# Tail of the mixture-of-experts phase: split load of the final weight unit, activation-table switches, and the closing RMS norm on the scalar and vector engines

A Trainium2 kernel in raw Bass, reviewed for correctness before it was run.

## The reference

~~~python
import jax, jax.numpy as jnp
from jax import lax
import numpy as np
D_MODEL = 1024
BATCH = 1
SEQ = 256
DEPTH = 2
D_MIX = D_MODEL
D_POOL = D_MIX // 2
POOL_WINDOWS = (2, 4, 8, 16)
N_POOL_GROUPS = len(POOL_WINDOWS)
POOL_GROUP_DIM = D_POOL // N_POOL_GROUPS
D_ATTN = D_MIX - D_POOL
NA_HEAD_DIM = 32
NA_HEADS = D_ATTN // NA_HEAD_DIM
D_IN = D_POOL + 3 * D_ATTN
GRID_W = 64
NA_KH_MAX = 8
NA_KW = 16
D_FF = 4 * D_MODEL
N_EXPERTS = 8
TOP_K = 2
D_FF_EXPERT = (7 * D_MODEL) // 2
MOE_BLOCK = 256
RMS_EPS = 1e-6
N_DENSE = (DEPTH + 1) // 2
N_MOE = DEPTH // 2
kernel_name = 'hybrid_pool_natten_moe_encoder'
def rmsnorm(x, g):
    xf = x.astype(jnp.float32)
    y = xf * lax.rsqrt(jnp.mean(xf * xf, axis=-1, keepdims=True) + RMS_EPS)
    return (y * g.astype(jnp.float32)).astype(x.dtype)
def pool_mixer(u, pool_w, pool_scale):
    S = u.shape[1]
    uf = u.astype(jnp.float32)
    cs = jnp.concatenate([jnp.zeros_like(uf[:, :1]), jnp.cumsum(uf, axis=1)], axis=1)
    t = np.arange(S)
    outs = []
    for g, w in enumerate(POOL_WINDOWS):
        c_lo, c_hi = g * POOL_GROUP_DIM, (g + 1) * POOL_GROUP_DIM
        lo = np.clip(t - w // 2, 0, S)
        hi = np.clip(t + w - w // 2, 0, S)
        csg = cs[:, :, c_lo:c_hi]
        win_mean = (csg[:, hi] - csg[:, lo]) / (hi - lo).astype(np.float32)[None, :, None]
        delta = (win_mean - uf[:, :, c_lo:c_hi]).astype(u.dtype)
        outs.append(jnp.einsum('bsc,cd->bsd', delta, pool_w[g]))
    return jnp.concatenate(outs, axis=-1) * pool_scale
def neighbourhood_attention(q, k, v, rpb):
    B, S = q.shape[0], q.shape[1]
    rows = S // GRID_W
    kh = min(NA_KH_MAX, rows)
    qg = (q * (NA_HEAD_DIM ** -0.5)).reshape(B, rows, GRID_W, NA_HEADS, NA_HEAD_DIM)
    kg = k.reshape(B, rows, GRID_W, NA_HEADS, NA_HEAD_DIM)
    vg = v.reshape(B, rows, GRID_W, NA_HEADS, NA_HEAD_DIM)
    cols = np.arange(GRID_W)
    c0 = np.clip(cols - NA_KW // 2, 0, GRID_W - NA_KW)
    col_idx = c0[:, None] + np.arange(NA_KW)[None, :]
    dc = col_idx - cols[:, None] + (NA_KW - 1)
    def one_row(r):
        r0 = jnp.clip(r - kh // 2, 0, rows - kh)
        k_rows = lax.dynamic_slice_in_dim(kg, r0, kh, axis=1)
        v_rows = lax.dynamic_slice_in_dim(vg, r0, kh, axis=1)
        k_nb = k_rows[:, :, col_idx]
        v_nb = v_rows[:, :, col_idx]
        q_row = lax.dynamic_index_in_dim(qg, r, axis=1, keepdims=False)
        s = jnp.einsum('bchd,bicjhd->bhcij', q_row, k_nb, preferred_element_type=jnp.float32)
        dr = r0 + jnp.arange(kh) - r + (NA_KH_MAX - 1)
        bias = rpb[:, dr[:, None, None], dc[None, :, :]]
        s = s + jnp.transpose(bias, (0, 2, 1, 3)).astype(jnp.float32)[None]
        p = jax.nn.softmax(s.reshape(B, NA_HEADS, GRID_W, kh * NA_KW), axis=-1)
        p = p.reshape(B, NA_HEADS, GRID_W, kh, NA_KW).astype(v.dtype)
        return jnp.einsum('bhcij,bicjhd->bchd', p, v_nb)
    out = lax.map(one_row, jnp.arange(rows))
    return jnp.transpose(out, (1, 0, 2, 3, 4)).reshape(B, S, D_ATTN)
def swiglu(x, wg, wu, wd):
    a = jnp.einsum('bsd,df->bsf', x, wg)
    b = jnp.einsum('bsd,df->bsf', x, wu)
    return jnp.einsum('bsf,fd->bsd', jax.nn.silu(a) * b, wd)
def moe_swiglu(h, w_router, w_gate, w_up, w_down):
    B, S, D = h.shape
    T = B * S
    xt = h.reshape(T, D)
    logits = jnp.einsum('td,de->te', xt, w_router, preferred_element_type=jnp.float32)
    top_logit, top_idx = lax.top_k(logits, TOP_K)
    gates = jax.nn.softmax(top_logit, axis=-1)
    A = T * TOP_K
    e_flat = top_idx.reshape(A)
    g_flat = gates.reshape(A)
    tok_flat = jnp.repeat(jnp.arange(T, dtype=jnp.int32), TOP_K)
    order = jnp.argsort(e_flat)
    e_sorted = e_flat[order]
    counts = jnp.bincount(e_flat, length=N_EXPERTS)
    padded = (counts + MOE_BLOCK - 1) // MOE_BLOCK * MOE_BLOCK
    start = jnp.cumsum(counts) - counts
    pad_end = jnp.cumsum(padded)
    pad_start = pad_end - padded
    dest = pad_start[e_sorted] + (jnp.arange(A) - start[e_sorted])
    n_blocks = (A + MOE_BLOCK - 1) // MOE_BLOCK + N_EXPERTS
    n_rows = n_blocks * MOE_BLOCK
    row_tok = jnp.zeros((n_rows,), jnp.int32).at[dest].set(tok_flat[order])
    row_gate = jnp.zeros((n_rows,), jnp.float32).at[dest].set(g_flat[order])
    block_expert = jnp.minimum(
        jnp.searchsorted(pad_end, jnp.arange(n_blocks) * MOE_BLOCK, side='right'), N_EXPERTS - 1)
    def run_block(args):
        tok, gate, e = args
        xb = xt[tok]
        a = xb @ w_gate[e]
        b = xb @ w_up[e]
        y = (jax.nn.silu(a) * b) @ w_down[e]
        return y * gate[:, None].astype(y.dtype)
    ys = lax.map(run_block, (row_tok.reshape(n_blocks, MOE_BLOCK),
                             row_gate.reshape(n_blocks, MOE_BLOCK), block_expert))
    out = jnp.zeros((T, D), h.dtype).at[row_tok].add(ys.reshape(n_rows, D).astype(h.dtype))
    return out.reshape(B, S, D)
def setup_inputs(seed: int = 0) -> dict:
    key = jax.random.key(seed)
    ks = jax.random.split(key, 17)
    f32 = jnp.float32
    def nrm(k, shape, scale):
        return jax.random.normal(k, shape, f32) * scale
    def gain(k, shape):
        return 1.0 + 0.05 * jax.random.normal(k, shape, f32)
    return {
        'x': nrm(ks[0], (BATCH, SEQ, D_MODEL), 1.0),
        'mix_norm_pre': gain(ks[1], (DEPTH, D_MODEL)),
        'mix_norm_post': gain(ks[2], (DEPTH, D_MODEL)),
        'ffn_norm_pre': gain(ks[3], (DEPTH, D_MODEL)),
        'ffn_norm_post': gain(ks[4], (DEPTH, D_MODEL)),
        'w_in': nrm(ks[5], (DEPTH, D_MODEL, D_IN), D_MODEL ** -0.5),
        'pool_w': nrm(ks[6], (DEPTH, N_POOL_GROUPS, POOL_GROUP_DIM, POOL_GROUP_DIM), POOL_GROUP_DIM ** -0.5),
        'pool_scale': gain(ks[7], (DEPTH, D_POOL)),
        'na_rpb': nrm(ks[8], (DEPTH, NA_HEADS, 2 * NA_KH_MAX - 1, 2 * NA_KW - 1), 0.1),
        'w_out': nrm(ks[9], (DEPTH, D_MIX, D_MODEL), D_MIX ** -0.5),
        'dense_w_gate': nrm(ks[10], (N_DENSE, D_MODEL, D_FF), D_MODEL ** -0.5),
        'dense_w_up': nrm(ks[11], (N_DENSE, D_MODEL, D_FF), D_MODEL ** -0.5),
        'dense_w_down': nrm(ks[12], (N_DENSE, D_FF, D_MODEL), D_FF ** -0.5),
        'moe_router': nrm(ks[13], (N_MOE, D_MODEL, N_EXPERTS), D_MODEL ** -0.5),
        'moe_w_gate': nrm(ks[14], (N_MOE, N_EXPERTS, D_MODEL, D_FF_EXPERT), D_MODEL ** -0.5),
        'moe_w_up': nrm(ks[15], (N_MOE, N_EXPERTS, D_MODEL, D_FF_EXPERT), D_MODEL ** -0.5),
        'moe_w_down': nrm(ks[16], (N_MOE, N_EXPERTS, D_FF_EXPERT, D_MODEL), D_FF_EXPERT ** -0.5),
    }
def reference(x, mix_norm_pre, mix_norm_post, ffn_norm_pre, ffn_norm_post, w_in, pool_w,
              pool_scale, na_rpb, w_out, dense_w_gate, dense_w_up, dense_w_down,
              moe_router, moe_w_gate, moe_w_up, moe_w_down):
    B, S, _ = x.shape
    h = x
    for layer in range(DEPTH):
        hn = rmsnorm(h, mix_norm_pre[layer])
        proj = jnp.einsum('bsd,de->bse', hn, w_in[layer])
        u = proj[..., :D_POOL]
        q = proj[..., D_POOL:D_POOL + D_ATTN].reshape(B, S, NA_HEADS, NA_HEAD_DIM)
        k = proj[..., D_POOL + D_ATTN:D_POOL + 2 * D_ATTN].reshape(B, S, NA_HEADS, NA_HEAD_DIM)
        v = proj[..., D_POOL + 2 * D_ATTN:].reshape(B, S, NA_HEADS, NA_HEAD_DIM)
        y_pool = pool_mixer(u, pool_w[layer], pool_scale[layer])
        y_na = neighbourhood_attention(q, k, v, na_rpb[layer])
        mix = jnp.einsum('bse,ed->bsd', jnp.concatenate([y_pool, y_na], axis=-1), w_out[layer])
        h = h + rmsnorm(mix, mix_norm_post[layer])
        hn = rmsnorm(h, ffn_norm_pre[layer])
        j = layer // 2
        if layer % 2 == 0:
            f = swiglu(hn, dense_w_gate[j], dense_w_up[j], dense_w_down[j])
        else:
            f = moe_swiglu(hn, moe_router[j], moe_w_gate[j], moe_w_up[j], moe_w_down[j])
        h = h + rmsnorm(f, ffn_norm_post[layer])
    return h
_drawn_inputs = setup_inputs
def setup_inputs(seed=0):
    import zlib
    import numpy as np
    out = dict(_drawn_inputs(seed))
    spreads = {}
    factors = {}
    for name, (base, spread) in spreads.items():
        noise = np.random.default_rng([zlib.crc32(name.encode()), seed]).standard_normal(out[name].shape)
        drawn = base * np.exp(spread * noise) if base else spread * noise
        out[name] = __import__('jax').numpy.asarray(drawn.astype(out[name].dtype))
    for name, factor in factors.items():
        out[name] = (out[name] * factor).astype(out[name].dtype)
    return out
~~~

## The kernel before

This version passed the check below.

Parts that the change does not touch are left out, as marked.

~~~python
from contextlib import ExitStack
import concourse.bass as bass
from concourse import mybir
from concourse.alu_op_type import AluOpType as ALU
ACT = mybir.ActivationFunctionType
AX = mybir.AxisListType
F32 = mybir.dt.float32
F32R = mybir.dt.float32r
I32 = mybir.dt.int32
P = 128
D = 1024
DT = D // P
S = 256
NT = S // P
DEPTH = 2
C4 = 512
C2 = 256
HEADS = 16
HD = 32
ROWS, COLS = 4, 64
QC = 32
WIN = 40
WIN0 = 24
KWIN = 16
RPB_H, RPB_R = 15 * 31, 31
SEEN = 3 * RPB_R + (WIN - 1) + 8 + 1
WORDS = -(-4 * 4 * SEEN // 32) * 32
RW = 3 * RPB_H + SEEN
MASKED = -1e30
EPS = 1e-6
POOL_PAD = 8
FE = 3584
DBLOCKS = 4096 // C4
NE = 8
CAP = 96
PAIR = 64
ITEM_CAP = (CAP, PAIR, CAP, CAP, PAIR, CAP, CAP, PAIR)
ITEM_RANK = (0, 5, 1, 2, 6, 3, 4, 7)
EXTRA = 5
ITEMS = NE + EXTRA
FH = FE // 2
FJ = FH // 4
DJ = D // 4
FT = FH // P
Q = 32
TG = CAP // Q
GROUPS = 8
RING = 3
STAGE = 3
MIX_LOADS = 6
DENSE_LOADS = 3 * DBLOCKS
MOE0 = 2 * MIX_LOADS + DENSE_LOADS
EARLY_UNITS = (8, 16)
UNIT = FE
SLOTS = 12
H_SLOT = 11
EXTRA_SLOTS = 8
def ffn_order(blocks):
    order = [("gate", 0), ("up", 0)]
    for b in range(1, blocks):
        order += [("gate", b), ("down", b - 1), ("up", b)]
    return order + [("down", blocks - 1)]
DENSE = ffn_order(DBLOCKS)
FILL_ENGINE = (0, 1, 0, 0, 0, 1, 0, 1)
FILLS = (FILL_ENGINE.count(0), FILL_ENGINE.count(1))
UNITS = 3 * DT
EXTRA_TURNS = UNITS // EXTRA_SLOTS
HALF_UNITS = DT // 2
BANKS = 2 * TG
PARTS = BANKS - 1
N_UNITS = NE * UNITS
SLOT_OF = [n % SLOTS for n in range(N_UNITS - 1)] + [0]
assert N_UNITS % SLOTS == 0 and H_SLOT not in SLOT_OF[N_UNITS - SLOTS + H_SLOT:]
LOADS = [SLOT_OF[:n].count(SLOT_OF[n]) + 1 for n in range(N_UNITS)]
TAKEN = [max([m for m in range(n) if SLOT_OF[m] == SLOT_OF[n]], default=-1) for n in range(N_UNITS)]
assert UNITS % EXTRA_SLOTS == 0 and HALF_UNITS * UNIT == FT * D
K_ID, K_TRI, K_ONE = 0, P, 2 * P
K_IOTA = 3 * P
K_MASK = K_IOTA + P
K_EDGE = K_MASK + 2 * WIN
K_LT = K_EDGE + 64
K_KEY = K_LT + 64
K_RANK = K_KEY + NE
K_EID = K_RANK + NE
K_CAP = K_EID + NE
K_ZERO = K_CAP + NE
K_EPS = K_ZERO + 2
K_SUM = K_EPS + 1
K_ALL = K_SUM + NE
def mixing_first_load(layer):
    return layer * (MIX_LOADS + DENSE_LOADS)
def hybrid_encoder(nc, x, mix_pre, mix_post, ffn_pre, ffn_post, w_in, pool_w, pool_scale, rpb,
                   w_out, d_gate, d_up, d_down, router, e_gate, e_up, e_down, consts, out):
    with ExitStack() as ctx:
        def sem(name):
            return ctx.enter_context(nc.semaphore(name))
# ... lines 97 to 108 left out
        addr = {}
        early = sb("early", [P, len(EARLY_UNITS) * UNIT])
        ring = [sb("ring0", [P, 8 * C4])]
        bias = sb("bias", [P, HEADS * 2 * ROWS * WIN])
# ... lines 113 to 121 left out
        pt23 = sb("pt23", [P, 2, D])
        sb("gap", [P, (addr["early"] + 4 * UNIT * H_SLOT - plan_top[0]) // 4])
        h = sb("h", [P, NT, D])
        gpost = sb("gpost", [P, D])
        router_sb = sb("router_sb", [P, DT, Q])
        rows = sb("rows", [8, P])
        cols = sb("cols", [P, 8])
        sb("spare", [P, (addr["early"] + 4 * UNIT * SLOTS - plan_top[0]) // 4])
        hs = sb("hs", [P, NT, D])
        hT_hi = sb("hT_hi", [P, DT, S], F32R)
# ... lines 132 to 174 left out
        spread = sb("spread", [P, NT, TG, P], over="gpre")
        units = [sb(f"unit{k}", [P, UNIT], over="early", skip=4 * UNIT * k) for k in range(SLOTS)]
        ident = cst[:, K_ID:K_ID + P]
        tri = cst[:, K_TRI:K_TRI + P]
# ... lines 179 to 218 left out
        def rows_first(seq):
            j = seq % (MIX_LOADS + DENSE_LOADS)
            return 4 <= j < MIX_LOADS or (j >= MIX_LOADS and DENSE[j - MIX_LOADS][0] == "down")
        psum = ctx.enter_context(nc.psum_tensor("psum", [P, 8 * C4], F32))
        pa, pb, pc, pd = (psum[:, 2 * C4 * n:2 * C4 * (n + 1)] for n in range(4))
        half_landed = [sem(f"half_landed{i}") for i in range(2)]
        w_landed = [sem(f"w_landed{i}") for i in range(RING)]
        unit_landed = [sem(f"unit_landed{i}") for i in range(SLOTS)]
        unit_done = sem("unit_done")
        hi_ready = sem("hi_ready")
# ... lines 229 to 270 left out
        rms_post = sem("rms_post")
        gained = sem("gained")
        bank_done = sem("bank_done")
        sum_ready = sem("sum_ready")
# ... lines 275 to 290 left out
        count_done = sem("count_done")
        slots_ready = sem("slots_ready")
        order_ready = sem("order_ready")
        items_ready = sem("items_ready")
        plan_ready = sem("plan_ready")
        cur_ready = sem("cur_ready")
        pick_ready = sem("pick_ready")
        pickw_ready = sem("pickw_ready")
        gate_done = sem("gate_done")
        up_done = sem("up_done")
        gather_done = sem("gather_done")
        x_ready = sem("x_ready")
        spread_tp = sem("spread_tp")
        spread_ready = sem("spread_ready")
        silu_done = sem("silu_done")
        product_done = sem("product_done")
        e_ready = sem("e_ready")
        y_act = sem("y_act")
        comb_done = sem("comb_done")
        facc_done = sem("facc_done")
        out_landed = sem("out_landed")
        h_parked = sem("h_parked")
        h_back = sem("h_back")
        gpost_back = sem("gpost_back")
        def wait_fill(eng, layer, f):
            n = FILL_ENGINE[f]
            eng.wait_ge((fill_act, fill_dve)[n], FILLS[n] * layer + FILL_ENGINE[:f + 1].count(n))
        def word_buffer(layer, quarter):
            return rwords[quarter % 2] if layer else words0[quarter]
        def load_rwords(eng, layer, quarter):
            n = 4 * layer + quarter
            first = layer * HEADS * RPB_H + 4 * quarter * RPB_H + 7 * RPB_R + RPB_R // 2 - 8
            if layer:
                eng.wait_ge(bias_part, 2 * (n - 1))
            for r in range(ROWS):
                at = first - RPB_R * r - (QC - 1)
                dst = word_buffer(layer, quarter)[QC * r:QC * (r + 1), :]
                if layer:
                    src = bass.AP(rpb.tensor, at, [[1, QC], [1, RW]])
                else:
                    src = bass.AP(rpb.tensor, at, [[1, QC], [RPB_H, 4], [1, SEEN]])
                    dst = dst.rearrange("p (h n) -> p h n", h=4)
                eng.dma_start(dst, src).then_inc(rwords_landed[layer][quarter], 16)
# ... lines 334 to 347 left out
        MH = 2 * MOE0
# ... lines 349 to 358 left out
        def count_step(half, s, groups):
            return 1 if groups == TG or half == s == 0 else 2
        def unit_slot(i, u):
            return SLOT_OF[i * UNITS + u] if isinstance(i, int) else u % EXTRA_SLOTS
        def unit_loads(i, u):
            if isinstance(i, int):
                return LOADS[i * UNITS + u]
            return (i - NE) * EXTRA_TURNS + (SLOT_OF.count(u % EXTRA_SLOTS) + u // EXTRA_SLOTS + 1)
        def ends(i):
# ... lines 368 to 379 left out
        def _(sp):
# ... lines 381 to 397 left out
                if seq == 2:
                    load_rwords(sp, 0, 2)
                    load_rwords(sp, 0, 3)
            def by_tile(w):
                return w.rearrange("(t p) n -> p t n", p=P)
            def load_mixing(layer):
                s0 = mixing_first_load(layer)
                wi, wo = by_tile(w_in[layer]), by_tile(w_out[layer])
                for j, c in enumerate((1, 2, 3, 0)):
                    load(s0 + j, wi[:, :, c * C4:(c + 1) * C4], DT)
                load(s0 + 4, wo[:, 4:8, :], 4)
                load(s0 + 5, wo[:, 0:4, :], 4)
            def load_unit(i, expert, u):
                part, v = u // DT, u % DT
                if part == 2:
                    src = e_down[0, expert].rearrange("e (h p t) n -> p (e h) (t n)", h=2, p=P)
                    at = v % HALF_UNITS * UNIT
                    src = src[:, v // HALF_UNITS, at:at + UNIT]
                else:
                    src = (e_gate, e_up)[part][0, expert].rearrange("e (t p) n -> p (e t) n", p=P)[:, v, :]
                slot = unit_slot(i, u)
                sp.dma_start(units[slot][:, :], src).then_inc(unit_landed[slot], 16)
            zeroth = slice(0, 1)
            load_mixing(0)
            for j, (what, b) in enumerate(DENSE):
                cut = slice(b * C4, (b + 1) * C4)
                if what == "down":
                    load(MIX_LOADS + j, by_tile(d_down[0, cut]), 4)
                else:
                    w = d_gate if what == "gate" else d_up
                    load(MIX_LOADS + j, by_tile(w[0])[:, :, cut], DT)
                if j in EARLY_UNITS:
                    load_unit(0, zeroth, EARLY_UNITS.index(j))
            load_mixing(1)
            sp.wait_ge(half_done, MH - 4)
            load_unit(0, zeroth, 2)
            sp.wait_ge(scored, GROUPS * DEPTH)
            load_unit(0, zeroth, 3)
            load_unit(0, zeroth, 4)
            sp.wait_ge(pv_done, GROUPS * DEPTH)
            sp.wait_ge(half_done, MH - 2)
            load_unit(0, zeroth, 5)
            sp.wait_ge(half_done, MH)
# ... lines 441 to 448 left out
            load_unit(0, zeroth, 11)
            for u in range(SLOTS, UNITS):
                sp.wait_ge(unit_done, TAKEN[u] + 1)
                load_unit(0, zeroth, u)
            sp.wait_ge(order_ready, 1)
            for i in range(1, NE):
                expert = bass.ds(sp.value_load(order[0:1, i:i + 1], min_val=0, max_val=NE - 1), 1)
                for u in range(UNITS):
                    sp.wait_ge(unit_done, TAKEN[i * UNITS + u] + 1)
                    load_unit(i, expert, u)
            sp.wait_ge(unit_done, max(n for n in range(N_UNITS) if SLOT_OF[n] == H_SLOT) + 1)
            sp.dma_start(h[:, :, :], out[0].rearrange("(t p) n -> p t n", p=P)).then_inc(h_back, 16)
            sp.dma_start(gpost[:, :], ffn_post[1].partition_broadcast(P)).then_inc(gpost_back, 16)
            sp.wait_ge(plan_ready, 1)
            extra = sp.value_load(plan[0:1, 7:8], min_val=0, max_val=EXTRA)
            with sp.Fori(0, EXTRA) as n:
                with sp.If(n < extra):
                    expert = bass.ds(sp.value_load(plan[0:1, bass.ds(n, 1)], min_val=0, max_val=NE - 1), 1)
                    for u in range(UNITS):
                        sp.wait_ge(unit_done, (n + NE) * UNITS + max(u - EXTRA_SLOTS + 1, 0))
                        load_unit(n + NE, expert, u)
            for t in range(NT):
# ... lines 471 to 474 left out
        def _(pool):
# ... lines 476 to 489 left out
            def build_bias(layer):
                for quarter in range(4):
                    pool.wait_ge(rwords_landed[layer][quarter], 64)
                    for b in range(2):
# ... lines 494 to 498 left out
                        pool.tensor_tensor(biasv[:, first:first + 7:2, b], words, m, ALU.add).then_inc(bias_part, 1)
                    if layer and quarter < 2:
                        load_rwords(pool, layer, quarter + 2)
            def window_means(layer):
# ... lines 503 to 508 left out
            def plan_items():
# ... lines 510 to 515 left out
                rho, slots, item, tmp = f(144, 16), f(160, 16), f(176, 16), f(192, 16)
                row, rank, key = f(208, 8), f(224, 8), f(232, 8)
                perm = f(256, 64).rearrange("p (i e) -> p i e", i=NE)
                big = f(320, 64).rearrange("p (e f) -> p e f", e=NE)
# ... lines 520 to 570 left out
                for n in range(EXTRA):
# ... lines 572 to 575 left out
                    link(pool.tensor_scalar(tmp8, inc, n + 0.5, None, ALU.is_lt))
                    sum_last(row[:, n:n + 1], tmp8, NE)
                link(pool.tensor_scalar(item_pos[:, :, NE:ITEMS], item_pos[:, :, NE:ITEMS], -1.0, None, ALU.add))
                if EXTRA < 7:
                    link(pool.memset(row[:, EXTRA:7], 0.0))
                link(pool.tensor_scalar(row[:, 0:7], row[:, 0:7], float(NE - 1), None, ALU.min))
                for n in range(EXTRA):
                    compare(tmp8, numbers, row[:, n:n + 1].broadcast_to([P, NE]), ALU.is_equal)
                    link(pool.tensor_tensor(tmp8, tmp8, item_expert, ALU.mult))
                    sum_last(row[:, n:n + 1], tmp8, NE)
                link(pool.tensor_copy(row[:, 7:8], inc[:, 7:8]))
                for a, pad in ((item_pos, -1.0), (item_gate, 0.0)):
                    link(pool.memset(a[:, :, ITEMS], pad))
                pool.tensor_copy(plan[0:1, :], row[0:1, :]).then_inc(plan_ready, 1)
            pool.dma_start(rows[:, :], pool_scale.rearrange("l (t p) -> (l t) p", p=P)).then_inc(rows_landed, 16)
            link(pool.memset(uT[:, :, :], 0.0))
# ... lines 592 to 621 left out
        def _(pe):
# ... lines 623 to 630 left out
            def open_half(n, dsts, half):
# ... lines 632 to 642 left out
                for kind, (k, tok) in ((1, (0, hT_lo)), (2, (1, hT_hi))):
                    if kind == 2:
                        pe.wait_ge(split_ready, half + 1)
                    for f in range(2):
                        for dt in range(DT):
                            if kind == 1 and f == 0 and dt % 4 == 0:
                                pe.wait_ge(hT_ready, 4 * n + 3 + dt // 4)
                            ins = mm(dsts[f], w[k][:, dt, f * P:(f + 1) * P], tok[:, dt, :],
# ... lines 651 to 799 left out
            def dense():
                h0 = 2 * MIX_LOADS
                def down(j, b, c, f, t, n):
                    w = [a[:, f, n * C4:(n + 1) * C4] for a in split_half(h0 + 2 * j + c)]
                    still = [a[:, 2 * c + f, t * P:(t + 1) * P] for a in (dhid_hi, dhid_lo)]
                    return product((pa, pb)[t][:, n * C4:(n + 1) * C4], still, w, b == c == f == 0,
                                   b == DBLOCKS - 1 and c == f == 1)
                def last_down(j, b):
                    for c in range(2):
# ... lines 809 to 820 left out
                for j, (what, b) in enumerate(DENSE):
                    if what == "down" and b == DBLOCKS - 1:
                        last_down(j, b)
                        continue
# ... lines 825 to 915 left out
            def expert_item(i, groups, before, after, first=False, last=False, extra=False):
                def landed(u):
                    pe.wait_ge(unit_landed[unit_slot(i, u)], unit_loads(i, u) * 16)
                def project_tokens(dt, u, half, s):
                    w = units[unit_slot(i, u)]
                    for j in range(4):
                        at = half * FH + j * FJ
                        ins = mm(bank(half, s)[quad(j)], xT[:, s, dt, :], w[:, at:at + FJ],
                                 start=dt == 0, stop=dt == DT - 1)
                    return ins
                def project_hidden(half, u, tiles, s):
                    for t in tiles:
                        for j in range(4):
                            at = t * D + j * DJ
                            w = units[unit_slot(i, u + at // UNIT)][:, at % UNIT:at % UNIT + DJ]
                            ins = mm(down_out[s][quad(j)], e[:, half, s, t, :], w, start=half == t == 0 and s != 2,
                                     stop=half == 1 and t == FT - 1, skip_group_check=s == 2)
                    return ins
                if not first:
                    pe.wait_ge(facc_done, ends(i) if extra else i)
                if extra:
                    gather(i, groups)
                pe.wait_ge(x_ready, i + 1)
                for dt in range(DT):
                    landed(dt)
                    for half in range(2):
                        for s in range(groups):
                            if first and dt == 0 and (half, s) == (1, 1):
                                pe.wait_ge(slots_ready, 1)
                            ins = project_tokens(dt, dt, half, s)
                            if dt == DT - 1 and (half, s) != (1, groups - 1):
                                ins.then_inc(gate_done, count_step(half, s, groups))
                    ins.then_inc(unit_done, 1)
                    if last and dt == 1:
                        combine(i - 1, before, last_out)
                    if last and dt == 3:
                        pe.wait_ge(facc_done, i + 1)
                        turn_picks(i, groups, pc)
                for dt in range(DT):
                    u = DT + dt
                    landed(u)
                    for half in range(2):
                        for s in range(groups):
                            if dt == 0:
                                pe.wait_ge(silu_done, ready_count(i, half, s, groups))
                            ins = project_tokens(dt, u, half, s)
                            if dt == DT - 1 and (half, s) != (1, groups - 1):
                                ins.then_inc(up_done, count_step(half, s, groups))
                    ins.then_inc(unit_done, 1)
                if not first:
                    pe.wait_ge(y_act, i)
                for v in range(0, DT, 2):
                    half, u = v // HALF_UNITS, 2 * DT + v
                    h0 = 2 * DT + half * HALF_UNITS
                    row = 7 * (v % HALF_UNITS) // 2
                    landed(u)
                    for s in range(groups):
                        if v % HALF_UNITS == 0:
                            pe.wait_ge(e_ready, ready_count(i, half, s, groups))
                        project_hidden(half, h0, range(row, row + 3), s)
                    if v == HALF_UNITS:
                        if not (first or last or extra):
                            combine(i - 1, before, comb_out)
                        if not last:
                            turn_picks(i, groups, pa)
                        if last or extra:
                            pe.wait_ge(spread_ready, i + 1)
                            sum_so_far(i)
                    landed(u + 1)
                    for s in range(groups):
                        ins = project_hidden(half, h0, range(row + 3, row + 4), s)
                    ins.then_inc(unit_done, 1)
                    if v == HALF_UNITS and not (last or extra):
                        pe.wait_ge(spread_ready, i + 1)
                        gather(i + 1, after)
                    for s in range(groups):
                        ins = project_hidden(half, h0, range(row + 4, row + 7), s)
                    ins.then_inc(unit_done, 1)
                if last or extra:
                    combine_end(i, groups)
            pe.wait_ge(zeros_ready, 1)
            keep_busy(pd, win_a[:, 0:P], win_a[:, 0:S], 12)
            pe.wait_ge(ident_landed, 16)
            transposes(0)
            mixing(0)
            transposes(1)
            dense()
            transposes(2)
            mixing(1)
            transposes(3)
            routing()
            for i in range(NE):
                g = [ITEM_CAP[n] // Q for n in (max(i - 1, 0), i)] + [ITEM_CAP[i + 1] // Q if i + 1 < NE else TG]
                expert_item(i, g[1], g[0], g[2], first=i == 0, last=i == NE - 1)
            extra = pe.value_load(plan[0:1, 7:8], min_val=0, max_val=EXTRA)
            with pe.Fori(0, EXTRA) as n:
                with pe.If(n < extra):
                    expert_item(n + NE, TG, TG, TG, extra=True)
        @block.scalar
        def _(act):
            counts = {"split": 0, "squares": 0}
            def split_to(n):
                while counts["split"] < n:
                    k = counts["split"]
                    seq, c = k // 2, k % 2
                    if seq < 2 and c == 0:
                        act.wait_ge(half_landed[seq], 16)
                    elif c == 0 or seq < 2:
                        act.wait_ge(w_landed[seq % RING], 16 * (seq // RING + 1))
                    if k >= STAGE:
# ... lines 1026 to 1029 left out
            def root(s):
                return act.activation(s, s, ACT.Sqrt, scale=1.0 / D, bias=st[:, 40:41])
            def rms(dst, src, c):
                counts["squares"] += 1
# ... lines 1034 to 1063 left out
            def root_of_sums(c):
                act.wait_ge(squares, counts["squares"])
                return act.activation(st[:, c:c + 1], st[:, c:c + 1], ACT.Sqrt, scale=1.0 / D,
                                      bias=st[:, 16 + c:17 + c])
            def norm_pair(n, value):
                act.preload_act_table(ACT.Sqrt)
                if n == 1:
                    act.wait_ge(bias_part, 8 * DEPTH)
                for t in range(NT):
                    post, pre = 8 + 2 * n + t, 2 * (n + 1) + t
                    for j in range(2):
                        if (t, j) == (1, 1):
                            act.wait_ge(half_done, value)
                        else:
                            act.wait_ge(bank_done, 3 * n + 2 * t + j + 1)
                        square((junk if n == 2 else pt23)[:, t, j * C4:(j + 1) * C4], (pa, pb)[t][:, j * C4:(j + 1) * C4], post + 16 * (1 - j))
                    act.wait_ge(sum_ready, 4 * n + 2 * t + 1)
                    root_of_sums(post).then_inc(rms_post, 1)
                    if t:
                        tokens_hi(n + 1, 0, 0)
                    for j in range(2):
                        act.wait_ge((h_half, h_ready)[j], 2 * n + t + 1)
                        square((junk if n == 2 else pt23)[:, t, j * C4:(j + 1) * C4], h[:, t, j * C4:(j + 1) * C4], pre + 16 * (1 - j))
                    act.wait_ge(sum_ready, 4 * n + 2 * t + 2)
                    root_of_sums(pre).then_inc(rms_pre, 1)
                for t in range(NT):
                    for k in range(1 - t, 2 if n < 2 else 1):
                        tokens_hi(n + 1, t, k)
            def last_norm(value):
                act.preload_act_table(ACT.Sqrt)
                for t in range(NT):
                    act.wait_ge(comb_done, value + t)
                    act.wait_ge(gained, t + 1)
                    rms(by_bank(pt23[:, t, :]), total[t], 14 + t).then_inc(rms_post, 1)
            def mixing(layer):
                h0 = 2 * mixing_first_load(layer)
                def fill_q():
                    act.wait_ge(half_done, h0 + 1)
                    for m in range(2):
                        dst = qT[:, m, :].rearrange("p (b r c) -> p r b c", b=2, r=ROWS)
                        ins = act.activation(dst, query_order(pc[:, m * S:(m + 1) * S]), ACT.Copy, scale=-HD ** -0.5)
                    ins.then_inc(fill_act, 1)
                def fill(f, dst):
                    act.wait_ge(half_done, h0 + f + 1)
                    src = pc[:, (f % 2) * C4:(f % 2 + 1) * C4]
                    act.activation(dst, src.rearrange("p (a n) -> p a n", a=2), ACT.Copy).then_inc(fill_act, 1)
                def exps(g):
                    b = g // 4
                    act.wait_ge(negmax_ready, GROUPS * layer + g + 1)
                    for m in range(4):
                        p = probs(g)[:, m, :, WIN0 * b:WIN0 * b + WIN]
                        ins = act.activation(p, p, ACT.Exp, scale=-1.0, bias=negmax[:, g % 2, m:m + 1],
                                             accum_out=sums[:, g % 2, m:m + 1])
                    ins.then_inc(exp_done, 1)
# ... lines 1118 to 1126 left out
                split_to(h0 + 3)
                act.preload_act_table(ACT.Exp)
                fill_q()
                split_to(h0 + 4 if layer == 0 else h0 + 5)
                fill(2, kT[:, 0:2, :])
                split_to(h0 + 6)
                for g in range(GROUPS):
# ... lines 1134 to 1144 left out
                    if g == 6:
                        fill(6, uT[:, 0:2, POOL_PAD:POOL_PAD + S])
                    if g % 2 and g < 7:
                        split_to(h0 + 7 + g // 2)
                probs_out(7)
# ... lines 1150 to 1159 left out
            def dense():
                h0 = 2 * MIX_LOADS
                for j, (what, b) in enumerate(DENSE):
                    for c in range(2):
                        k = h0 + 2 * j + c
                        if k < 2 * (MIX_LOADS + DENSE_LOADS) - 1:
                            split_to(k + 3)
                        if what == "gate":
                            act.wait_ge(half_done, k + 1)
                            if b:
                                act.wait_ge(dhid_ready, 2 * (b - 1) + c + 1)
                            act.activation(dsilu[:, c, :], pc[:, c * C4:(c + 1) * C4], ACT.Silu).then_inc(
                                dsilu_ready, 1)
                        elif what == "up":
                            act.wait_ge(dprod_ready, 2 * b + c + 1)
                            act.activation(dhid_hi[:, 2 * c:2 * c + 2, :],
                                           dsilu[:, c, :].rearrange("p (f n) -> p f n", f=2), ACT.Copy).then_inc(
                                dhid_hi_ready, 1)
            def spread_in(i, groups, bank, combined_before):
                act.wait_ge(spread_tp, i + 1)
                if combined_before is not None:
                    act.wait_ge(comb_done, combined_before)
                act.activation(spread[:, :, 0:groups, :], bank[:, :].rearrange("p (t s n) -> p t s n", t=NT, n=P)[
                    :, :, 0:groups, :], ACT.Copy).then_inc(spread_ready, 1)
            def expert_item(i, groups, first=False, last=False, extra=False):
                if last:
                    spread_in(i, groups, pc, i)
                for half in range(2):
                    for s in range(groups):
                        if (half, s) == (1, groups - 1):
                            act.wait_ge(unit_done, i * UNITS + DT)
                        else:
                            act.wait_ge(gate_done, i * PARTS + bank_count(half, s, groups))
                        act.activation(hid[:, half, s, :], bank(half, s), ACT.Silu).then_inc(
                            silu_done, bank_step(s, groups))
                if not last:
                    spread_in(i, groups, pa, None if first else ends(i) - 1 if extra else i)
                act.wait_ge(unit_done, i * UNITS + UNITS)
                both = pd[:, :].rearrange("p (b n) -> p b n", b=2)[:, :, 0:DJ]
                ins = act.activation(y[:, 0:2, :], both, ACT.Copy)
                if groups == TG:
                    ins = act.activation(y[:, 2, :], down_out[2], ACT.Copy)
                ins.then_inc(y_act, 1)
            act.preload_act_table(ACT.Sqrt)
            first_norm()
            mixing(0)
            norm_pair(0, 2 * MIX_LOADS)
            act.preload_act_table(ACT.Silu)
            dense()
            norm_pair(1, 2 * (MIX_LOADS + DENSE_LOADS))
            mixing(1)
            norm_pair(2, MH)
            act.wait_ge(lshift_ready, 1)
            act.activation(rt[:, 48:64], rt[:, 32:48], ACT.Exp).then_inc(lexp_done, 1)
            act.preload_act_table(ACT.Silu)
            for i in range(NE):
                expert_item(i, ITEM_CAP[i] // Q, first=i == 0, last=i == NE - 1)
            act.wait_ge(plan_ready, 1)
            extra = act.value_load(plan[0:1, 7:8], min_val=0, max_val=EXTRA)
            with act.Fori(0, EXTRA) as n:
                with act.If(n < extra):
                    expert_item(n + NE, TG, extra=True)
            last_norm(extra * 2 + NE)
        @block.vector
        def _(dve):
# ... lines 1225 to 1309 left out
                    residual_part(t, 1, post).then_inc(h_ready, 1)
                    dve.wait_ge(squares, base + 3)
                    mean_and_eps(pre)
                    if t:
                        tokens_lo(n + 1, 0, n // 2)
                    dve.wait_ge(rms_pre, 2 * (n + 1) + t + 1)
                    rms_inverse(pre)
                    for j in range(2):
                        cut = slice(j * C4, (j + 1) * C4)
                        dve.scalar_tensor_tensor(out=hs[:, t, cut], in0=h[:, t, cut], scalar=st[:, pre:pre + 1],
                                                 in1=gpre[:, cut], op0=ALU.mult, op1=ALU.mult).then_inc(
                            (hs_half, hs_ready)[j], 1)
                for t, k in ((0, 1), (1, 0), (1, 1)) if n < 2 else ((1, 1),):
                    tokens_lo(n + 1, t, k)
            def last_norm(value):
                dve.wait_ge(gpost_back, 16)
                dve.wait_ge(h_back, 16)
                for t in range(NT):
                    dve.wait_ge(comb_done, value + t)
                    dve.tensor_tensor(by_bank(hs[:, t, :]), total[t], by_bank(gpost[:, :]), ALU.mult).then_inc(
                        gained, 1)
                for t in range(NT):
                    dve.wait_ge(gained, t + 1)
                    dve.wait_ge(rms_post, 2 * 3 + t + 1)
                    rms_inverse(14 + t)
                    dve.scalar_tensor_tensor(out=h[:, t, :], in0=hs[:, t, :], scalar=st[:, 14 + t:15 + t],
                                             in1=h[:, t, :], op0=ALU.mult, op1=ALU.add).then_inc(h_ready, 1)
            def mixing(layer):
                h0 = 2 * mixing_first_load(layer)
                def fill_q():
                    dve.wait_ge(half_done, h0 + 2)
                    for m in range(2, 4):
                        dst = qT[:, m, :].rearrange("p (b r c) -> p r b c", b=2, r=ROWS)
                        ins = dve.tensor_scalar(dst, query_order(pc[:, m * S:(m + 1) * S]), -HD ** -0.5, None, ALU.mult)
                    ins.then_inc(fill_dve, 1)
                def fill(f, dst):
                    dve.wait_ge(half_done, h0 + f + 1)
                    dve.tensor_copy(dst, pc[:, C4:2 * C4].rearrange("p (a n) -> p a n", a=2)).then_inc(fill_dve, 1)
                def add_bias(g):
                    b = g // 4
                    if g in (0, 2):
                        dve.wait_ge(bias_part, 8 * layer + 4 + 2 * g)
                    if g >= 2:
# ... lines 1353 to 1476 left out
            def make_picks(i, groups):
                at, nxt = [slice(n, n + 1) if isinstance(n, int) else bass.ds(n, 1) for n in (i, i + 1)]
                dve.tensor_copy(cur[:, 0, :], item_pos[:, :, at].rearrange("p t i -> p (t i)"))
                dve.tensor_copy(cur[:, 1, :], item_gate[:, :, at].rearrange("p t i -> p (t i)"))
                dve.tensor_copy(cur[:, 2, :], item_pos[:, :, nxt].rearrange("p t i -> p (t i)")).then_inc(cur_ready, 1)
                dve.wait_ge(cur_ready, i + 2)
                slot = iota[:, 0:Q * groups].rearrange("p (s r) -> p s r", s=groups).unsqueeze(2).broadcast_to(
                    [P, groups, 4, Q])
                for t in range(NT):
                    ins = dve.tensor_scalar(pickw[:, t, 0:groups * P].rearrange("p (s j r) -> p s j r", j=4, r=Q), slot,
                                            cur[:, 0, t:t + 1], cur[:, 1, t:t + 1], ALU.is_equal, ALU.mult)
                ins.then_inc(pickw_ready, 1)
# ... lines 1489 to 1504 left out
            def hidden(i, half, s, groups):
# ... lines 1506 to 1511 left out
                if (half, s) == (1, groups - 1):
                    dve.wait_ge(unit_done, i * UNITS + 2 * DT)
                else:
                    dve.wait_ge(up_done, i * PARTS + bank_count(half, s, groups))
# ... lines 1516 to 1520 left out
                dve.transpose(hid[:, half, s, :], buf.rearrange("p t r -> p (t r)")).then_inc(
                    e_ready, bank_step(s, groups))
            def expert_item(i, groups, after, first=False, last=False, extra=False):
                if extra:
                    combined_end(i - 1)
                    make_pick(i, groups)
# ... lines 1527 to 1531 left out
                dve.wait_ge(items_ready, 2)
                if last:
                    make_picks(i, groups)
                    combined(i - 1, last_out)
                for half in range(2):
                    for s in range(groups):
                        hidden(i, half, s, groups)
                if last:
                    return
                make_picks(i, groups)
                if extra:
                    return
                make_pick(i + 1, after)
# ... lines 1545 to 1569 left out
_INS = ['x', 'mix_norm_pre', 'mix_norm_post', 'ffn_norm_pre', 'ffn_norm_post', 'w_in', 'pool_w', 'pool_scale',
# ... lines 1571 to 1600 left out
def kernel(**inputs):
# ... lines 1602 to 1606 left out
    for name in _INS:
        a = np.ascontiguousarray(inputs[name])
        arrays[f"in_{name}"] = a
        args.append(nc.dram_tensor(f"in_{name}", a.shape, mybir.dt.from_np(a.dtype), kind="ExternalInput").ap())
    consts = shape_constants()
    arrays["in_consts"] = consts
    args.append(nc.dram_tensor("in_consts", consts.shape, F32, kind="ExternalInput").ap())
    args.append(nc.dram_tensor("out", (1, S, D), F32, kind="ExternalOutput").ap())
# ... lines 1615 to 1618 left out
~~~

## The change

The change shortens the end of the kernel. The last weight unit of the eighth expert is loaded as two DMAs, so the PE can work on hidden tiles 11 and 12 while the last 1024 columns are still in flight. The Sqrt table is loaded right after the last Silu rather than at the closing norm, and extra items load Silu again for themselves. In `last_norm` the scalar engine squares each total as soon as it is combined, and the vector engine finishes token tile 0 before it starts tile 1.

~~~diff
--- before.py
+++ after.py
@@ -68,8 +68,9 @@
 HALF_UNITS = DT // 2
 BANKS = 2 * TG
 PARTS = BANKS - 1
 N_UNITS = NE * UNITS
+LAST_CUT = UNIT - D
 SLOT_OF = [n % SLOTS for n in range(N_UNITS - 1)] + [0]
 assert N_UNITS % SLOTS == 0 and H_SLOT not in SLOT_OF[N_UNITS - SLOTS + H_SLOT:]
 LOADS = [SLOT_OF[:n].count(SLOT_OF[n]) + 1 for n in range(N_UNITS)]
 TAKEN = [max([m for m in range(n) if SLOT_OF[m] == SLOT_OF[n]], default=-1) for n in range(N_UNITS)]
@@ -308,8 +309,9 @@
         y_act = sem("y_act")
         comb_done = sem("comb_done")
         facc_done = sem("facc_done")
         out_landed = sem("out_landed")
+        last_landed = sem("last_landed")
         h_parked = sem("h_parked")
         h_back = sem("h_back")
         gpost_back = sem("gpost_back")
         def wait_fill(eng, layer, f):
@@ -415,8 +417,12 @@
                     src = src[:, v // HALF_UNITS, at:at + UNIT]
                 else:
                     src = (e_gate, e_up)[part][0, expert].rearrange("e (t p) n -> p (e t) n", p=P)[:, v, :]
                 slot = unit_slot(i, u)
+                if isinstance(i, int) and (i, u) == (NE - 1, UNITS - 1):
+                    sp.dma_start(units[slot][:, 0:LAST_CUT], src[:, 0:LAST_CUT]).then_inc(unit_landed[slot], 16)
+                    sp.dma_start(units[slot][:, LAST_CUT:UNIT], src[:, LAST_CUT:UNIT]).then_inc(last_landed, 16)
+                    return
                 sp.dma_start(units[slot][:, :], src).then_inc(unit_landed[slot], 16)
             zeroth = slice(0, 1)
             load_mixing(0)
             for j, (what, b) in enumerate(DENSE):
@@ -987,10 +993,17 @@
                     ins.then_inc(unit_done, 1)
                     if v == HALF_UNITS and not (last or extra):
                         pe.wait_ge(spread_ready, i + 1)
                         gather(i + 1, after)
-                    for s in range(groups):
-                        ins = project_hidden(half, h0, range(row + 4, row + 7), s)
+                    if last and v == DT - 2:
+                        for s in range(groups):
+                            project_hidden(half, h0, range(row + 4, row + 6), s)
+                        pe.wait_ge(last_landed, 16)
+                        for s in range(groups):
+                            ins = project_hidden(half, h0, range(row + 6, row + 7), s)
+                    else:
+                        for s in range(groups):
+                            ins = project_hidden(half, h0, range(row + 4, row + 7), s)
                     ins.then_inc(unit_done, 1)
                 if last or extra:
                     combine_end(i, groups)
             pe.wait_ge(zeros_ready, 1)
@@ -1089,12 +1102,10 @@
                 for t in range(NT):
                     for k in range(1 - t, 2 if n < 2 else 1):
                         tokens_hi(n + 1, t, k)
             def last_norm(value):
-                act.preload_act_table(ACT.Sqrt)
                 for t in range(NT):
                     act.wait_ge(comb_done, value + t)
-                    act.wait_ge(gained, t + 1)
                     rms(by_bank(pt23[:, t, :]), total[t], 14 + t).then_inc(rms_post, 1)
             def mixing(layer):
                 h0 = 2 * mixing_first_load(layer)
                 def fill_q():
@@ -1181,8 +1192,10 @@
                     act.wait_ge(comb_done, combined_before)
                 act.activation(spread[:, :, 0:groups, :], bank[:, :].rearrange("p (t s n) -> p t s n", t=NT, n=P)[
                     :, :, 0:groups, :], ACT.Copy).then_inc(spread_ready, 1)
             def expert_item(i, groups, first=False, last=False, extra=False):
+                if extra:
+                    act.preload_act_table(ACT.Silu)
                 if last:
                     spread_in(i, groups, pc, i)
                 for half in range(2):
                     for s in range(groups):
@@ -1191,8 +1204,10 @@
                         else:
                             act.wait_ge(gate_done, i * PARTS + bank_count(half, s, groups))
                         act.activation(hid[:, half, s, :], bank(half, s), ACT.Silu).then_inc(
                             silu_done, bank_step(s, groups))
+                if last or extra:
+                    act.preload_act_table(ACT.Sqrt)
                 if not last:
                     spread_in(i, groups, pa, None if first else ends(i) - 1 if extra else i)
                 act.wait_ge(unit_done, i * UNITS + UNITS)
                 both = pd[:, :].rearrange("p (b n) -> p b n", b=2)[:, :, 0:DJ]
@@ -1327,9 +1342,8 @@
                 for t in range(NT):
                     dve.wait_ge(comb_done, value + t)
                     dve.tensor_tensor(by_bank(hs[:, t, :]), total[t], by_bank(gpost[:, :]), ALU.mult).then_inc(
                         gained, 1)
-                for t in range(NT):
                     dve.wait_ge(gained, t + 1)
                     dve.wait_ge(rms_post, 2 * 3 + t + 1)
                     rms_inverse(14 + t)
                     dve.scalar_tensor_tensor(out=h[:, t, :], in0=hs[:, t, :], scalar=st[:, 14 + t:15 + t],
~~~

## The check

The check is the build for the chip, then a run in the instruction-level simulator with its race detector on. The run must end, and the outputs must be finite and agree with the reference within bounds. The ways it can end:

A. it passes
B. a data race: two accesses to the same memory (SBUF, PSUM or DRAM) that nothing orders, a PSUM bank conflict among them
C. a semaphore race: a wait that different increments can meet, or an increment or clear that is not ordered with a wait and can change what the wait sees
D. deadlock or hang: instructions wait on each other for ever, whether the build finds the cycle, the simulator stops, or the run times out
E. NaN or inf turns up in an output or on the way
F. wrong values: finite, but they differ from the reference by more than the check allows
G. a read of memory that was never written or still holds another tile's data, or an access out of bounds
H. the build refuses the kernel: no space, an operand or instruction that the hardware rules do not allow, or a check of the builder such as low-precision accumulation
I. the chip stops the program with an error

## The review, before the run

**Split load, columns.** `LAST_CUT = UNIT - D` is 3584 - 1024 = 2560. At v = 6, `row` is 7 and tiles 7 to 13 span units 22 and 23. Tile 13 starts at 13 * 1024 = 13312, and 13312 - 3 * 3584 = 2560, so it fills columns 2560 to 3583 of unit 23. Tile 10's second half, tile 11 and tile 12 end at column 2560. `landed(u + 1)` covers those, and `pe.wait_ge(last_landed, 16)` covers tile 13. By then `src` is two-dimensional, so `src[:, 0:LAST_CUT]` is legal.

**Split load, counts.** Unit 191 sits in slot 0. The first DMA alone raises `unit_landed[0]` by 16, so `LOADS` and the extra items' `unit_loads` still hold. `last_landed` has one producer and one wait. The previous user of slot 0 is unit 180, and SP waits for `TAKEN[...] + 1` = 181. Extra items refill slot 0 only after `unit_done` reaches 192. That increment sits on a PE matmul issued after both landing waits. Safe.

**PSUM accumulation.** The start flag stays on half 0, tile 0, and the stop on half 1, tile 13. Visiting the groups twice only interleaves accumulations that were already interleaved. `ins` is still the last matmul issued.

**Activation tables.** After the Sqrt preload, the item uses only `ACT.Copy`, which every set carries. An extra item loads Silu first and leaves Sqrt behind. With zero extras, the last ordinary item has left Sqrt. Both paths into `last_norm` agree.

**Closing norm, counts.** Three `norm_pair` calls leave `rms_post` at 6, so waits for 7 and 8 match the two increments from ACT. The DVE's waits on `gained` are met by its own earlier instructions. ACT no longer depends on DVE here, so no cycle exists. `st` columns 14 and 15 are separate, and DVE touches each after its `rms_post`. The write to `pt23` follows `comb_done`, after the PE has finished with the weight slots there. Safe.

**Closing norm, PSUM access: least trusted.** `total` is not shown. The PE signals it through `comb_done` after `sum_so_far` and `combine_end`, and the PE can write only PSUM, so `total[t]` is in PSUM. Two engines read it:

- ACT: `act.wait_ge(comb_done, value + t)`, then `rms(by_bank(pt23[:, t, :]), total[t], 14 + t)`.
- DVE: `dve.wait_ge(comb_done, value + t)`, then `dve.tensor_tensor(by_bank(hs[:, t, :]), total[t], by_bank(gpost[:, :]), ALU.mult)`.

The old version put `act.wait_ge(gained, t + 1)` between them, so ACT read only after DVE had finished. That wait carries no visible data dependency: ACT does not use `hs`, and `pt23` is not touched by the DVE product. Its apparent purpose was to keep the two engines off the same banks.

The change deletes it and adds no replacement. At t = 0 both engines are released by the same count, 8 with no extra items. Each then reads 1024 fp32 columns per partition, roughly a microsecond on either engine, so the reads can overlap if `h` and `gpost` are already back. At t = 1, DVE waits for `rms_post` 7, which orders it after ACT's tile 0 only. ACT may be reading `total[1]` when DVE starts on it.

The Trainium skill's page "PSUM — Partial Sum Buffer" counts two reads by ScalarE and VectorE on one bank and quadrant as a collision, not only a read against a write. It reports wrong data for the colliding readers. The rest of the kernel respects this: `fill_q` gives ACT the first bank of `pc` and DVE the second.

What remains open is whether the detector flags a read against a read. If it only pairs accesses that include a write, the version passes, since the arithmetic is unchanged.

Chances: A 30%, B 60%, C 2%, D 2%, E 1%, F 2%, G 1%, H 1%, I 1%.

Forecast: B

## The result

The version failed with a data race.

~~~text
PsumBankConflict: PSUM bank conflict (core 0): Activation READ(psum) and the earlier DVE READ(psum) both use PSUM bank 0, partitions 0-31, and nothing orders them: the earlier instruction is DVE instruction #560 and engine Activation is only synchronized with DVE instructions through #559. Two engines may not access one 2048-byte PSUM bank within the same 32-partition quadrant at the same time, reads included and whether or not their bytes overlap (here partitions 0-127 on DVE and 0-127 on Activation): the bank is one single-ported RAM per partition and the hardware does not arbitrate. On trn2 the NEFF runs to completion and NRT reports TRAINIUM_NC_ERROR_TYPE_PSUM_COLLISION (NRT_EXEC_COMPLETED_WITH_ERR, code 1004), a colliding read can return corrupted data and a colliding Activation or DVE write is mostly dropped; measured for every pairing of a PE write, an Activation read or write and a DVE read or write in one block, clean across quadrants and across banks. Order the two with a semaphore wait, or put them on different banks. (neuron-cc's scheduler fences such pairs, in a pass concourse does not run; Tile serializes the accesses to each PSUM bank.)
Prior Instruction I-14110 : DVE TensorTensor wait:S[comb_done]>=R[DVE_tmp_14107] out=[dt.float32@hs_72_set:[[2048, 128], [1, 1024]]] in=[dt.float32@psum_set:[[4096, 128], [512, 4], [1, 256]], dt.float32@gpost_67_set:[[1024, 128], [1, 1024]]] op=AluOpType.mult  update:S[gained]++1
Current Instruction I-12861 : ACT Activation wait:S[comb_done]>=R[Activation_tmp_12858] out=[dt.float32@pt23_64_set:[[2048, 128], [1, 1024]], dt.float32@st_77_set+14:[[64, 128], [1, 1]]] in=[dt.float32@psum_set:[[4096, 128], [512, 4], [1, 256]], 0, 1, 0] func=ActivationFunctionType.Square  update:S[squares]++1
~~~

## The repair

A later version passed the same check. Against the failing version:

~~~diff
--- before.py
+++ after.py
@@ -1099,18 +1099,19 @@
                         square((junk if n == 2 else pt23)[:, t, j * C4:(j + 1) * C4], h[:, t, j * C4:(j + 1) * C4], pre + 16 * (1 - j))
                     act.wait_ge(sum_ready, 4 * n + 2 * t + 2)
                     root_of_sums(pre).then_inc(rms_pre, 1)
                 for t in range(NT):
                     for k in range(1 - t, 2 if n < 2 else 1):
                         tokens_hi(n + 1, t, k)
             def last_norm(value):
                 for t in range(NT):
                     act.wait_ge(comb_done, value + t)
+                    act.wait_ge(gained, t + 1)
                     rms(by_bank(pt23[:, t, :]), total[t], 14 + t).then_inc(rms_post, 1)
             def mixing(layer):
                 h0 = 2 * mixing_first_load(layer)
                 def fill_q():
                     act.wait_ge(half_done, h0 + 1)
                     for m in range(2):
                         dst = qT[:, m, :].rearrange("p (b r c) -> p r b c", b=2, r=ROWS)
                         ins = act.activation(dst, query_order(pc[:, m * S:(m + 1) * S]), ACT.Copy, scale=-HD ** -0.5)
                     ins.then_inc(fill_act, 1)
@@ -1337,18 +1338,19 @@
                 for t, k in ((0, 1), (1, 0), (1, 1)) if n < 2 else ((1, 1),):
                     tokens_lo(n + 1, t, k)
             def last_norm(value):
                 dve.wait_ge(gpost_back, 16)
                 dve.wait_ge(h_back, 16)
                 for t in range(NT):
                     dve.wait_ge(comb_done, value + t)
                     dve.tensor_tensor(by_bank(hs[:, t, :]), total[t], by_bank(gpost[:, :]), ALU.mult).then_inc(
                         gained, 1)
+                for t in range(NT):
                     dve.wait_ge(gained, t + 1)
                     dve.wait_ge(rms_post, 2 * 3 + t + 1)
                     rms_inverse(14 + t)
                     dve.scalar_tensor_tensor(out=h[:, t, :], in0=hs[:, t, :], scalar=st[:, 14 + t:15 + t],
                                              in1=h[:, t, :], op0=ALU.mult, op1=ALU.add).then_inc(h_ready, 1)
             def mixing(layer):
                 h0 = 2 * mixing_first_load(layer)
                 def fill_q():
                     dve.wait_ge(half_done, h0 + 2)
~~~

## Which parts matter

Each of these was run through the same check:

- only the part of the repair at lines 1108 to 1108 (from `rms(by_bank(pt23[:, t, :]), total[t], 14 + t).then_inc(rms_post, 1)`) of the failing version: passed the check
- only the part of the repair at lines 1346 to 1346 (from `dve.wait_ge(gained, t + 1)`) of the failing version: failed with a data race, as before

## Why

**The fault.** The change removes the line `act.wait_ge(gained, t + 1)` from the scalar engine's `last_norm`. It stood between `act.wait_ge(comb_done, value + t)` and `rms(by_bank(pt23[:, t, :]), total[t], 14 + t)`. On the vector engine, `dve.tensor_tensor(by_bank(hs[:, t, :]), total[t], by_bank(gpost[:, :]), ALU.mult)` reads the same `total[t]` and then raises `gained`. With the wait gone, the one wait left in ACT's loop ahead of the `rms` call is on `comb_done`, and DVE's read waits for that same count, after its `gpost_back` and `h_back` waits.

**The message, matched to the code.**
- The DVE instruction is a `TensorTensor` multiply from `psum_set` and `gpost` into `hs`, and it raises `gained`. Its output has no offset in `hs`, so t = 0.
- The ACT instruction is a `Square` from `psum_set` into `pt23`, with its sum going to `st_77_set+14`. Column 14 + t = 14 also gives t = 0.
- Both inputs are `[[4096, 128], [512, 4], [1, 256]]` with no offset. That is 256 columns in each of four consecutive 512-column banks starting at bank 0, on all 128 partitions.
- Both instructions carry a `comb_done` wait and no other. The detector says Activation is synchronized with DVE only through #559, and the conflicting read is #560.

No data passes between these two reads, and neither changes a byte of PSUM. They conflict because a bank is one single-ported RAM per partition, as the message states.

**A second unordered pair at t = 1.** In the failing version DVE reaches its second multiply after `dve.wait_ge(rms_post, 2 * 3 + t + 1)` with t = 0. That orders it after ACT's work on tile 0, not after ACT's read of `total[1]`. In its second turn ACT's loop again waits for `comb_done` and, in the lines shown, for no DVE count. The run stopped at t = 0, so this pair was not reported.

**What the repair does.** It restores `act.wait_ge(gained, t + 1)` and splits the DVE loop in two again. The runs of the parts decide between them.
- The ACT wait alone passed. `gained` is raised by the DVE multiply itself, so ACT's read of `total[t]` now starts after DVE's read of it has completed, for both values of t. This is a real ordering and therefore a cure.
- The second DVE loop header alone failed as before. It changes when DVE starts its second multiply, but adds nothing that ACT waits for.

The fused DVE loop does not deadlock once the wait is back. DVE raises `gained` before it waits for `rms_post`, and that `gained` count is the one DVE count that the loop shown makes ACT wait for. The passing run of the part confirms it.

**Not involved.** The repair keeps the two-part load of the last unit, `last_landed`, the split of `project_hidden`, and the moved `preload_act_table` calls. The repaired version passed with all of them.

**Not settled.** The definition of `total` is left out and the message shows only `total[0]`. The before version let DVE read `total[1]` while ACT read `total[0]`, with no visible line ordering them, and it passed. That suggests the two lie in different banks, unless left-out lines order them. Whether the fused DVE loop saves time was not run.

## On a chip

Yes, if the two engines are reading one bank at the same time. That can happen because one `comb_done` count releases both, once `h` and `gpost` are back for DVE, and each read covers 1024 columns per partition. The Trainium skill's page "PSUM — Partial Sum Buffer" reports that a ScalarE read together with a VectorE read on one bank and quadrant raised `PSUM_COLLISION` on every execute measured (status 1004), with colliding readers mostly getting wrong data; here that would corrupt the sum of squares or the gained product, and so the output. This kernel itself was not run on a chip.

## The review in hindsight

The forecast was right, and it named the exact cause. The deciding step was to ask what the deleted wait had ordered besides data: "Its apparent purpose was to keep the two engines off the same banks." The review had first established that `total[t]` must lie in PSUM, because the PE writes nowhere else. It then paired the two readers and saw that one `comb_done` count releases both.

It also found the unordered pair at t = 1, and it saw that `rms_post` 7 orders DVE after ACT's tile 0 only. The part runs agree with its placing of the fault: the ACT wait alone cures it.

Its remaining doubt was whether the detector flags a read against a read. The tool's message answers that with "reads included". Holding 30% back for a pass was reasonable, since no line of the kernel could settle what the detector pairs.

The clearances of the split load and the `rms_post` counts are borne out by the repaired version, which keeps both and passes. Whether an extra item ran in the check is not shown.

## What to carry to other kernels

When a change deletes a wait that carries no data, list every PSUM operand on both sides of it. The wait may be all that keeps two engines off one bank, and two reads conflict just as a read and a write do. A shared "producer done" semaphore orders each reader after the producer and leaves the readers unordered with each other. Reordering the work of one engine need not replace a wait on the other; check that the second reader waits for an increment that proves the first reader's instruction complete, such as one attached to it.
